# A change to a kernel

A Trainium2 kernel in Tile. Each change is traced through the code before it is run; then its result is given, and at the end why.

## The inputs

From the reference program:

~~~python
D_MODEL = 1024
BATCH = 1
SEQ = 256
DEPTH = 2
D_FF = 2816
DN_HEADS = 4
DN_HEAD_DIM = 128
DN_KEY_DIM = DN_HEADS * DN_HEAD_DIM
DN_VAL_DIM = DN_HEADS * DN_HEAD_DIM
DN_CONV = 4
DN_CHUNK = 64
CV_CHANNELS = 512
CV_KERNEL = 31
MLA_HEADS = 4
MLA_Q_LORA = 384
MLA_KV_LORA = 256
MLA_NOPE = 128
MLA_ROPE = 64
MLA_V = 128
ATTN_BLOCK = 128
ROPE_THETA = 10000.0
N_BRANCHES = 3
DEEPNORM_ALPHA = (2 * DEPTH) ** 0.25
DEEPNORM_BETA = (8 * DEPTH) ** -0.25
NORM_EPS = 1e-5
IN_SIZES = (DN_KEY_DIM, DN_KEY_DIM, DN_VAL_DIM, DN_VAL_DIM, DN_HEADS, DN_HEADS,
            2 * CV_CHANNELS, MLA_Q_LORA, MLA_KV_LORA, MLA_ROPE, N_BRANCHES * D_MODEL)
D_IN = sum(IN_SIZES)
DEPTH_2 = 1
D_MIX = D_MODEL
D_LRU = D_MIX // 2
D_ATTN = D_MIX - D_LRU
N_LRU_BLOCKS = 8
LRU_BLOCK = D_LRU // N_LRU_BLOCKS
CONV_WIDTH = 4
LRU_C = 8.0
N_HEADS = 8
HEAD_DIM = D_ATTN // N_HEADS
MOBA_BLOCK = 256
MOBA_TOPK = 3
Q_CHUNK = 32
REL_BUCKETS = 32
REL_MAX_DIST = 128
N_GROUPS = 4
EXPERTS_PER_GROUP = 8
def setup_inputs(seed=0):
    out = dict(first_inputs(seed))
    for name, value in second_inputs(seed + 1).items():
        if name != "x":
            out[name + "_2"] = value
    return out
def setup_inputs(seed=0):
    import zlib
    import numpy as np
    out = dict(_drawn_inputs(seed))
    spreads = {}
    factors = {'b_gate': 8.0,
     'dn_a_log': 3.704,
     'dn_norm_w': 27.286,
     'cv_glu_b': 8.0,
     'cv_dw_b': 8.0,
     'cv_ln_g': 8.0,
     'cv_ln_b': 8.0,
     'cv_b_pw2': 8.0,
     'mla_q_norm_w': 8.0,
     'mla_kv_norm_w': 8.0,
     'b_ada_2': 3.498,
     'conv_b_2': 6.182,
     'w_gate_a_2': 2.793,
     'b_gate_a_2': 55.992,
     'b_gate_x_2': 8.0,
     'norm_lru_g_2': 8.0,
     'norm_attn_g_2': 8.0,
     'ln1_b_2': 2.717,
     'b_router_group_2': 56.506,
     'b_router_expert_2': 54.953,
     'ln2_b_2': 2.76}
    for name, (base, spread) in spreads.items():
        noise = np.random.default_rng([zlib.crc32(name.encode()), seed]).standard_normal(out[name].shape)
        drawn = base * np.exp(spread * noise) if base else spread * noise
        out[name] = jnp.asarray(drawn.astype(out[name].dtype))
    for name, factor in factors.items():
        out[name] = (out[name] * factor).astype(out[name].dtype)
    return out
~~~

## The kernel

This version passes the check below. Parts that the changes do not touch are left out, as marked.

~~~python
import numpy as np
from contextlib import ExitStack
import concourse.bass as bass
import concourse.tile as tile
from concourse import mybir
F32 = mybir.dt.float32
F32R = mybir.dt.float32r
I32 = mybir.dt.int32
AF = mybir.ActivationFunctionType
OP = mybir.AluOpType
AX = mybir.AxisListType
PSUM = bass.MemoryType.PSUM
UNIT = 1024
# ... lines 14 to 29 left out
def rows(w, k):
# ... lines 31 to 38 left out
def a_units(lay, w, cols):
    nk = w.shape[0] // 128
    tiles = [[rows(w, k)[:, c:c + 128] for k in range(nk)] for c in cols]
    per = max(1, 8 // nk)
    for i in range(0, len(tiles), per):
        lay.add(sum(tiles[i:i + per], []))
def b_units(lay, w, c0, c1):
    nk, n = w.shape[0] // 128, c1 - c0
    per = UNIT // n
# ... lines 48 to 52 left out
    tiles = lambda c0, n: [c0 + 128 * i for i in range(n)]
# ... lines 54 to 94 left out
def conv_constants():
# ... lines 96 to 98 left out
    own = three(np.arange(128) + 30)
    before = np.zeros((128, 240))
# ... lines 101 to 128 left out
    lay.add([rows(router, k) for k in range(8)])
# ... lines 130 to 135 left out
    for _ in range(4):
# ... lines 137 to 156 left out
        self.tiles = tiles
# ... lines 158 to 161 left out
class K:
    def __init__(self, ctx, tc, ap):
        self.tc, self.nc, self.ap = tc, tc.nc, ap
        nc = self.nc
        P = lambda name, bufs, **k: ctx.enter_context(tc.tile_pool(name=name, bufs=bufs, **k))
        self.const = P("const", 1)
        self.raw_p = P("raw", 3)
        self.wh_p = P("wh", 6)
        self.wl_p = P("wl", 6)
# ... lines 171 to 173 left out
        self.bt = P("bt", 2)
# ... lines 175 to 183 left out
        self.ps = self.psums.enter_context(tc.tile_pool(name="ps", bufs=1, space=PSUM))
        self.next_unit = 0
# ... lines 186 to 194 left out
        nc.gpsimd.iota(self.down, pattern=[[-1, 32]], base=64, channel_multiplier=0,
                       allow_small_or_imprecise_dtypes=True)
        self.ones = self.const.tile([128, 1], F32, name="ones")
# ... lines 198 to 203 left out
    def mask(self, i):
# ... lines 205 to 209 left out
    def t1(self, name, dt=F32):
        return self.s1.tile([128, 256], dt, name=name, tag="s1")
    def sm(self, n, name):
        return self.tiny.tile([128, 16], F32, name=name, tag="tiny")[:, :n]
    def bank(self, tag):
        if tag == "acc":
            return self.sums.tile([128, 512], F32, name=tag)
        return self.ps.tile([128, 512], F32, name=tag, tag=tag, bufs=2)
    def unit(self, n=UNIT, where="w", times=None):
        nc, u = self.nc, self.next_unit
        self.next_unit += 1
        raw = self.raw_p.tile([128, UNIT], F32, name="raw")
# ... lines 222 to 231 left out
        if where == "w":
            wh = self.wh_p.tile([128, UNIT], F32R, name="wh")
            wl = self.wl_p.tile([128, UNIT], F32R, name="wl")
        elif where == "g":
            w = self.gt.tile([128, 2, UNIT], F32R, name="wg", tag="gate")
            wh, wl = w[:, 0], w[:, 1]
        else:
            wh, wl = (self.bt.tile([128, UNIT], F32R, name=n, tag=n) for n in ("bh", "bl"))
# ... lines 240 to 249 left out
    def mm3(self, out, a, b, start, stop, skip=False):
        nc = self.nc
        (ah, al), (bh, bl) = a, b
        nc.tensor.matmul(out, ah, bh, start=start, stop=False, skip_group_check=skip)
        nc.tensor.matmul(out, ah, bl, start=False, stop=False, skip_group_check=skip)
        return nc.tensor.matmul(out, al, bh, start=False, stop=stop, skip_group_check=skip)
# ... lines 256 to 258 left out
    def transposes(self, p, srcs):
        return [self.nc.tensor.transpose(p[:, 128 * j:128 * j + 128], s, self.ident) for j, s in enumerate(srcs)]
    def proj_a(self, xT, ncol, use, tag="gu", nk=8):
        for _ in self.gen_a(xT, ncol, use, tag, nk):
            pass
    def gen_a(self, xT, ncol, use, tag="gu", nk=8):
        xh, xl = xT
        per = max(1, 8 // nk)
        for c in range(0, ncol, 2):
            p = self.bank(tag).rearrange("p (j t) -> p j t", j=2)
            for j in range(2):
                if (c + j) % per == 0:
                    wh, wl = self.unit(min(per, ncol - c - j) * nk * 128)
# ... lines 272 to 277 left out
        for _ in self.gen_b(xT, n, use, tag, nk):
            pass
    def gen_b(self, xT, n, use, tag="gu", nk=8, where="w"):
        xh, xl = xT
        per = UNIT // n
        units = []
        for t in range(2):
            p = self.bank(tag)
            ts = slice(128 * t, 128 * t + 128)
            for k in range(nk):
                if t == 0 and k % per == 0:
                    units.append(self.unit(min(per, nk - k) * n, where[len(units) % len(where)]))
                wh, wl = units[k // per]
# ... lines 291 to 304 left out
        for _ in self.gen_out(xT, acc, nk, start, pat, times):
            pass
        return acc
    def gen_out(self, xT, acc, nk=8, start=False, pat="wwgwbwwg", times=None):
        xh, xl = xT
        units = [self.unit(where=pat[k], times=times) for k in range(nk)]
        for t in range(2):
# ... lines 312 to 314 left out
            for k in range(nk):
                wh, wl = units[k]
# ... lines 317 to 321 left out
    def ffn(self, xT, coef, part):
# ... lines 323 to 330 left out
        def gu(c, t, prev):
# ... lines 332 to 334 left out
            for d in range(8):
                if d == 4 and prev:
                    turn(*prev)
                wh, wl = units[c][d // 2]
# ... lines 339 to 354 left out
        def down(c, t):
# ... lines 356 to 358 left out
            for half in range(2):
                for k in range(2):
                    wh, wl = units[c][4 + k]
# ... lines 362 to 365 left out
        prev = None
        for u in seq + [(a, 0), (b, 0)]:
# ... lines 368 to 374 left out
            prev = u
        for _ in ada:
# ... lines 377 to 387 left out
        self.nc.sync.dma_start(t, bass.AP(tensor=src.tensor, offset=src.offset + row * n, ap=[[0, 128], [1, n]]))
        return t
    def rsqrt(self, out, in_, add, mul=1.0):
        nc, n = self.nc, in_.shape[-1]
        v = self.sm(n, "rsv")
        nc.vector.tensor_scalar(v, in_, mul, add, op0=OP.mult, op1=OP.add)
# ... lines 394 to 398 left out
        st = self.sm(12, "st").rearrange("p (a b) -> p a b", a=2)
# ... lines 400 to 429 left out
        for tr in self.turns:
# ... lines 431 to 439 left out
    def new_bT(self):
        return [self.bt.tile([128, 4, 256], F32R, name=n, tag=n) for n in ("bh", "bl")]
    def rope_tables(self):
# ... lines 443 to 445 left out
        nc.sync.dma_start(pos_i, bass.AP(tensor=src.tensor, offset=src.offset, ap=[[1, 128], [128, 2]]))
        pos = self.const.tile([128, 2], F32, name="pos")
# ... lines 448 to 450 left out
        nc.sync.dma_start(inv, bass.AP(tensor=src.tensor, offset=src.offset, ap=[[0, 128], [1, 32]]))
        self.cs = self.const.tile([128, 2, 2, 32], F32, name="cs")
# ... lines 453 to 479 left out
    def mixer1(self, l, xT, coef):
        nc = self.nc
        st = type("State", (), {})()
        st.l, st.xT = l, xT
        st.cols = self.const.tile([128, N_COLS], F32, name="cols", tag="cols", bufs=1)
        nc.sync.dma_start(st.cols, self.ap["mixcols"][l])
        st.row = self.bcast("mixrow", l, N_ROW, self.const, "row")
        st.half = self.const.tile([128, 28], F32, name="half", tag="half", bufs=1)
# ... lines 488 to 491 left out
        main, fill = self.delta(st), self.others(st)
        for _ in main:
            next(fill, None)
        for _ in fill:
# ... lines 496 to 508 left out
        self.proj_a(st.yT, 8, third, nk=4)
# ... lines 510 to 512 left out
        st.sml = []
        st.cq, st.ckv = self.new_bT(), self.new_bT()
# ... lines 515 to 550 left out
    def qkv(self, st):
        nc = self.nc
        st.ch = {}
        C = lambda i: st.cols[:, i:i + 1]
# ... lines 555 to 571 left out
    def delta(self, st):
# ... lines 573 to 619 left out
        st.scale_q = cq
        yield
        st.o = []
        S = None
        for t in range(2):
            ts = slice(128 * t, 128 * t + 128)
            c1 = lambda a, h: a[:, 4 * t + h:4 * t + h + 1]
            pg = self.bank("acc")
# ... lines 628 to 652 left out
            X, XT = self.ta("X"), self.ta("XT")
# ... lines 654 to 727 left out
        st.yT = self.new_bT()
# ... lines 729 to 745 left out
    def others(self, st):
        nc, xT, row = self.nc, st.xT, st.row
        C = lambda i: st.cols[:, i:i + 1]
# ... lines 749 to 819 left out
        st.gate = {}
        def gate(b):
            g = st.gate[b] = self.gt.tile([128, 8, 256], F32, name="gate", tag="gate")
# ... lines 823 to 828 left out
        for _ in conv():
# ... lines 830 to 834 left out
        def use_qr(t, p):
# ... lines 836 to 843 left out
            x1, x2 = r5[:, :, :32], r5[:, :, 32:]
# ... lines 845 to 856 left out
        yield from self.gen_b(st.cq, 256, use_qr, nk=3)
# ... lines 858 to 863 left out
        yield from self.gen_a(st.cq, 4, keep(qn), nk=3)
        yield from self.gen_a(st.ckv, 4, keep(kn), nk=2)
# ... lines 866 to 869 left out
        yield from self.gen_b(st.ckv, 512, use_v, nk=2)
# ... lines 871 to 881 left out
        yield from self.gen_a(oT, 8, first, nk=4)
# ... lines 883 to 888 left out
        yield from self.gen_a(ycT, 8, second, nk=4)
        st.z = []
# ... lines 891 to 898 left out
        yield from gate(0)
    def attention(self, st, qn, kn, vv, qrT, krT, oT, between):
        nc = self.nc
        sc = 192.0 ** -0.5
        neg = self.mask(M_NEG)
        for i in range(2):
# ... lines 905 to 907 left out
            qs = slice(128 * i, 128 * i + 128)
            m, nm, sums, rc = (self.sm(4, k) for k in ("mx", "nm", "sums", "rc"))
            banks = [self.bank("tr") for _ in range(nk)]
            P = [self.t2("P") for _ in range(nk)]
            sv, pv = [], []
            for h in range(4):
                s = banks[h * nk // 4][:, (h * w) % 512:(h * w) % 512 + w]
                sv.append(s)
                pv.append(P[h * nk // 4][:, (h * w) % 512:(h * w) % 512 + w])
# ... lines 917 to 919 left out
            for b, bk in enumerate(banks):
                v = bk.rearrange("p (h k) -> p h k", h=n)
                nc.vector.tensor_add(v[:, :, w - 128:], v[:, :, w - 128:], neg[:, None, :].to_broadcast([128, n, 128]))
                nc.vector.tensor_reduce(m[:, n * b:n * b + n], v, axis=AX.X, op=OP.max)
            nc.vector.tensor_scalar_mul(nm, m, -sc)
            for h in range(4):
                nc.scalar.activation(pv[h], sv[h], AF.Exp, scale=sc, bias=nm[:, h:h + 1], accum_out=sums[:, h:h + 1])
# ... lines 927 to 929 left out
            next(between, None)
            yield
            PT = []
            for kt in range(nk):
                pp = self.bank("tr")
                self.transposes(pp, [pv[h][:, 128 * kt:128 * kt + 128] for h in range(4)])
                t = self.t2("PT")
                nc.scalar.activation(t, pp, AF.Copy)
                PT.append(t)
            po = self.bank("tr")
            for h in range(4):
                hs = slice(128 * h, 128 * h + 128)
                for kt in range(nk):
                    nc.tensor.matmul(po[:, hs], vv[kt][:, hs], PT[kt][:, hs], start=kt == 0, stop=kt == nk - 1)
            self.split(oT[0][:, :, qs], oT[1][:, :, qs], po.rearrange("p (h q) -> p h q", h=4))
            next(between, None)
            yield
# ... lines 947 to 963 left out
    def ada(self, part):
# ... lines 965 to 967 left out
        if part == 3:
            cols = self.cols2 = self.const.tile([128, N_COLS2], F32, name="cols2", tag="cols", bufs=1)
# ... lines 970 to 976 left out
        c = [self.ta("c") for _ in range(2)]
        for k in range(2):
            nc.sync.dma_start(c[k], bass.AP(tensor=src.tensor, offset=src.offset + 512 * k, ap=[[0, 128], [1, 512]]))
            nc.scalar.activation(c[k], c[k], AF.Silu)
        for i in range(12):
            j = 12 * part + i
            for k in range(2):
                raw = self.ta("ada")
                nc.sync.dma_start(raw, self.ap["wada"][j][:, 512 * k:512 * k + 512])
                ins = nc.vector.scalar_tensor_tensor(raw, raw, 1.0, c[k], op0=OP.mult, op1=OP.mult,
                                                     accum_out=self.mod2[:, k, j:j + 1])
                self.after(ins, self.behind)
            if i % 4 != 2:
                yield
# ... lines 991 to 1000 left out
    def mod_rows(self, js, g=None):
        nc = self.nc
        if g is None:
            g = self.gt.tile([128, 8, 256], F32, name="mrow", tag="gate").rearrange("p a b -> p (a b)")
        out = []
        for n, j in enumerate(js):
            for half in range(2):
                p = self.bank("tr")
                for i in range(4):
                    col = self.mod[:, 8 * j + 4 * half + i:8 * j + 4 * half + i + 1]
                    nc.tensor.matmul(p[:, 128 * i:128 * i + 128], col.to_broadcast([128, 128]), self.ident,
                                     start=True, stop=True)
                nc.scalar.activation(g[:, 1024 * n + 512 * half:1024 * n + 512 * half + 512], p, AF.Copy)
            out.append(g[:, 1024 * n:1024 * n + 1024])
        return out
    def norm_mod(self, src, eps, gb, h, js, xT, rows=None, ready=None):
        nc = self.nc
        sc, sh = (self.mod[:, 8 * j:8 * j + 8] for j in js)
        if rows:
            rsc, rsh = self.mod_rows(js)
        kept = []
        def modulate(t, behind=None):
            for s, v in zip(half, kept[t]):
# ... lines 1024 to 1027 left out
        def lower(t, behind=None):
            for s, v in zip(half, kept[t]):
                ins = nc.gpsimd.tensor_tensor(out=rows[t][1][:, s], in0=v, in1=rows[t][0][:, s].bitcast(F32), op=OP.subtract)
                if behind:
                    self.after(ins, behind)
        def upper(t, behind=None):
            for s, v in zip(half, kept[t]):
                ins = nc.scalar.activation(rows[t][0][:, s], v, AF.Copy)
                if behind:
                    self.after(ins, behind)
        half = [slice(512 * k, 512 * k + 512) for k in range(2)]
        for t in range(2):
            if t and rows:
# ... lines 1041 to 1045 left out
            for s, xk, k in zip(half, x, range(2)):
                n = self.t2("n")
                nc.vector.scalar_tensor_tensor(n, xk, mu, gb[0][:, s], op0=OP.subtract, op1=OP.mult)
                nc.vector.scalar_tensor_tensor(h[t][:, s], n, rs, gb[1][:, s], op0=OP.mult, op1=OP.add,
                                               accum_out=s1[:, k:k + 1])
# ... lines 1051 to 1054 left out
            for s, k in zip(half, range(2)):
                nc.scalar.activation(jq, h[t][:, s], AF.Square, bias=w[:, 0:1], scale=1.0 / 32, accum_out=s2[:, k:k + 1])
# ... lines 1057 to 1059 left out
            ts = slice(128 * t, 128 * t + 128)
            vs = []
            whole = self.raw_p.tile([128, UNIT], F32, name="raw") if rows else None
            for s, k in zip(half, range(2)):
                v = whole[:, s] if rows else self.t2("v")
                nc.scalar.activation(v, h[t][:, s], AF.Identity, bias=w[:, 3:4], scale=w[:, 2:3])
                p = self.bank("tr")
# ... lines 1067 to 1079 left out
            if t and not rows:
                self.hold = [ends] * 2 + [None] * 2
            kept.append(vs)
            yield
        if not rows:
# ... lines 1085 to 1089 left out
    def mixer2(self, xT, h, ln):
        nc = self.nc
        cols = self.cols2
        C = lambda i: cols[:, i:i + 1]
# ... lines 1094 to 1096 left out
        def use_v(t, p):
            v = self.t2("vv")
            nc.scalar.activation(v, p, AF.Copy)
            vv.append(v)
        gv = self.gen_b(xT, 512, use_v, where="ppqq")
        next(gv)
        for g in (ln, gv):
            for _ in g:
                pass
        g1, = self.mod_rows((2,))
        bias = self.gt.tile([128, 8, 2, 128], F32, name="bias", tag="gate")
        nc.sync.dma_start(bias.rearrange("p a b c -> p (a b c)"), self.ap["relbias"])
        nc.vector.tensor_add(bias[:, :, 1], bias[:, :, 1], self.mask(M_NEG)[:, None, :].to_broadcast([128, 8, 128]))
        qT, kz = [], []
        def use_q(c, p):
            t = self.t2("qT")
            nc.scalar.activation(t, flat(p), AF.Copy)
            qT.extend([t[:, :256], t[:, 256:]])
        self.proj_a(xT, 4, use_q)
        def use_k(c, p):
            for j in range(2):
# ... lines 1118 to 1120 left out
                nc.scalar.activation(t[:64, :256], p[:64, j], AF.Copy)
                nc.scalar.activation(t[64:, 256:], p[64:, j], AF.Copy)
# ... lines 1123 to 1125 left out
        def use_x(c, p):
            o = self.t2("xc")
            for j in range(2):
                oj = o[:, 256 * j:256 * j + 256]
                w0 = D_CONV + 4 * (c + j)
                nc.vector.tensor_scalar(oj, p[:, j], C(w0 + 3), C(D_CB + c + j), op0=OP.mult, op1=OP.add)
                for s in (1, 2, 3):
                    nc.vector.scalar_tensor_tensor(oj[:, s:], p[:, j, :256 - s], C(w0 + 3 - s), oj[:, s:],
# ... lines 1134 to 1136 left out
        def gates():
            raw = self.raw_p.tile([128, UNIT], F32, name="raw")
            nc.sync.dma_start(raw, self.ap["wpk"][self.next_unit])
            self.next_unit += 1
            wg = [self.ta("wg") for _ in range(2)]
            for k in range(2):
                nc.scalar.activation(wg[k], raw[:, 512 * k:512 * k + 512], AF.Copy)
            for k, (lst, b0) in enumerate(((la, D_BA), (gi, D_BX))):
                for c in range(0, 4, 2):
                    p = self.bank("gu")
                    o = self.ta("rg")
                    for j in range(2):
                        js = slice(256 * j, 256 * j + 256)
                        nc.tensor.matmul(p[:, js], wg[k][:, 128 * (c + j):128 * (c + j) + 128], xc[c // 2][:, js],
                                         start=True, stop=True)
                        nc.scalar.activation(o[:, js], p[:, js], AF.Tanh, bias=hb[:, 4 * k + c + j:4 * k + c + j + 1], scale=0.5)
                        if k == 0:
                            nc.vector.tensor_scalar(o[:, js], o[:, js], 1.0, sp[:, c + j:c + j + 1], op0=OP.add, op1=OP.mult)
                    lst.append(o)
        hs = []
        def lru():
# ... lines 1158 to 1170 left out
            for i in range(2):
                nc.vector.tensor_mul(gi[i], gi[i], aa2[i])
                hl = self.ta("hl")
                for j in range(2):
                    js = slice(256 * j, 256 * j + 256)
# ... lines 1176 to 1180 left out
        def norms(sq, t, col):
            nc.tensor.matmul(pn[:, col:col + 1], sq, self.ones, start=True, stop=True)
            self.rsqrt(rs[:, col:col + 1], pn[:, col:col + 1], 1e-5, 1.0 / 512)
        def attention(i):
            nk = i + 1
            w = 128 * nk
            qs = slice(128 * i, 128 * i + 128)
            n = 4 // nk
            po = self.bank("acc").rearrange("p (c t) -> p c t", c=4)
            for hg in range(2):
                nm, sums, rc = self.sm(4, "nm"), self.sm(4, "sums"), self.sm(4, "rc")
                Ps, sv = [self.t2("P") for _ in range(nk)], []
                for b in range(nk):
                    bk = self.bank("tr")
# ... lines 1195 to 1201 left out
                    nc.vector.tensor_reduce(nm[:, n * b:n * b + n], v3(Ps[b]), axis=AX.X, op=OP.max, negate=True)
                for m in range(4):
                    Ph = Ps[m * nk // 4][:, (m * w) % 512:(m * w) % 512 + w]
                    nc.scalar.activation(Ph, Ph, AF.Exp, bias=nm[:, m:m + 1], accum_out=sums[:, m:m + 1])
# ... lines 1206 to 1209 left out
                yield
                PT = []
                for kt in range(nk):
                    pp = self.bank("tr")
                    self.transposes(pp, [sv[m][:, 128 * kt:128 * kt + 128] for m in range(4)])
                    t = self.t2("PT")
                    nc.scalar.activation(t, pp, AF.Copy)
                    PT.append(t)
                for m in range(4):
                    hh = 4 * hg + m
                    half = slice(64 * (m % 2), 64 * (m % 2) + 64)
                    for kt in range(nk):
                        nc.tensor.matmul(po[half, hh // 2], vv[kt][:, 64 * hh:64 * hh + 64],
                                         PT[kt][:, 128 * m:128 * m + 128], start=kt == 0, stop=kt == nk - 1)
            o = self.t2("oat")
            o4 = o.rearrange("p (c t) -> p c t", c=4)
            nc.scalar.activation(o, flat(po), AF.Copy)
# ... lines 1227 to 1233 left out
        def use_y(c, p):
# ... lines 1235 to 1238 left out
            self.gain(hs[i].rearrange("p (j t) -> p j t", j=2), c, D_NL, mT, slice(0, 256))
# ... lines 1240 to 1244 left out
        for g in (a0, x, a0, x, a0):
            next(g, None)
        gates()
        next(x, None)
        next(a1)
        lru()
        for g in (y, a1, y, a1, y):
            next(g, None)
# ... lines 1253 to 1258 left out
        def res(t, q):
            if q == 0:
                next(ga)
# ... lines 1262 to 1265 left out
                next(gl)
# ... lines 1267 to 1270 left out
    def gain(self, o, c, gcol, mT, ts):
        nc = self.nc
        for j in range(o.shape[1]):
            g = self.cols2[:, gcol + c + j:gcol + c + j + 1]
            nc.scalar.activation(mT[0][:, c + j, ts], o[:, j], AF.Copy, scale=g)
            nc.vector.scalar_tensor_tensor(mT[1][:, c + j, ts], o[:, j], g, mT[0][:, c + j, ts].bitcast(F32),
                                           op0=OP.mult, op1=OP.subtract)
    def cuts(self, tile):
        at = 0
        def cut(p, n):
            nonlocal at
# ... lines 1282 to 1284 left out
    def router(self, xT, late):
        nc, mo = self.nc, self.mo
# ... lines 1287 to 1298 left out
        raw = self.raw_p.tile([128, UNIT], F32, name="raw")
        nc.sync.dma_start(raw[:, :288], self.ap["wpk"][self.next_unit][:, :288])
        self.next_unit += 1
        wx = self.wh_p.tile([128, UNIT], F32R, name="wh")[:, :576].rearrange("p (k n) -> p k n", k=8)
        r3 = raw[:, :288].rearrange("p (k n) -> p k n", k=8)
        nc.scalar.activation(wx[:, :, :36], r3, AF.Copy)
        nc.vector.tensor_sub(wx[:, :, 36:], r3, wx[:, :, :36].bitcast(F32))
        p = self.bank("gu")[:72, :256]
# ... lines 1307 to 1309 left out
        lt = self.t1("lt")
        self.behind = nc.scalar.activation(lt[:72], p, AF.Identity, bias=rb[:72, :1])
        for _ in late:
            pass
        L = self.bank("tr")[:, :72].rearrange("p (t n) -> p t n", t=2)
# ... lines 1315 to 1318 left out
        def best(x, n):
            m, hot, place = new(1), new(n), new(1)
            nc.vector.tensor_reduce(m, x, axis=AX.X, op=OP.max)
            nc.vector.tensor_tensor(out=hot, in0=x, in1=wide(m, n), op=OP.is_equal)
            nc.vector.tensor_tensor(out=hot, in0=hot, in1=down[:, :, :n], op=OP.mult)
            nc.vector.tensor_reduce(place, hot, axis=AX.X, op=OP.max)
            nc.vector.tensor_tensor(out=hot, in0=hot, in1=wide(place, n), op=OP.is_equal)
            return m, hot
# ... lines 1327 to 1337 left out
        def weights():
            dg, gs, d, w1, w2, G, H = new(4), new(1), new(1), new(1), new(1), new(32), new(32)
            nc.vector.tensor_tensor(out=dg, in0=g4, in1=wide(mg, 4), op=OP.subtract)
            nc.scalar.activation(dg, dg, AF.Exp)
            nc.vector.tensor_reduce(gs, dg, axis=AX.X, op=OP.add)
            nc.vector.tensor_sub(d, m2, m1)
            nc.scalar.activation(d, d, AF.Exp)
            nc.vector.scalar_tensor_tensor(w1, d, 1.0, gs, op0=OP.add, op1=OP.mult)
            nc.vector.reciprocal(w1, w1)
            nc.vector.tensor_mul(w2, w1, d)
            nc.vector.tensor_tensor(out=G, in0=A, in1=wide(w1, 32), op=OP.mult)
            nc.vector.tensor_tensor(out=H, in0=B, in1=wide(w2, 32), op=OP.mult)
            nc.vector.tensor_add(G, G, H)
            gx = mo.tile([128, 2, 64], F32R, name="gx")
            self.split(gx[:, :, :32], gx[:, :, 32:], G)
            return gx
        return A, B, weights
    def moe(self, xT, rows, late, h):
        nc, tc = self.nc, self.tc
        self.stage.close()
        mo = self.mo = self.stage.enter_context(tc.tile_pool(name="mo", bufs=1))
        pool_ps = self.psums
        pool_ps.close()
        self.ps = pool_ps.enter_context(tc.tile_pool(name="ps1", bufs=1, space=PSUM))
        acc, g2 = self.opened
        own = self.gt.tile([128, 4, 512], F32, name="own", tag="gate")
        iota = own[:, 3]
        nc.gpsimd.iota(iota, pattern=[[1, 512]], base=0, channel_multiplier=0, allow_small_or_imprecise_dtypes=True)
        self.rw = own[:, 2]
        cut = self.cuts(own[:, 1])
        self.fold, ef, lo, one_f, S = cut(72, 36), cut(32, 32), cut(64, 4), cut(128, 32), cut(64, 32)
        cut = self.cuts(self.wl_p.tile([128, UNIT], F32R, name="wl"))
        before, ones, er, C, M, C2, act, before2, hot = (
            cut(p, n) for p, n in ((128, 128), (128, 128), (32, 32), (128, 66), (128, 128), (128, 128), (64, 4), (32, 64), (64, 128)))
        C, M, C2 = (a.rearrange("p (t e) -> p t e", t=2) for a in (C, M, C2))
        hot = hot.rearrange("p (c j) -> p c j", c=4)
        zeros = mo.tile([128, 128], F32R, name="zeros")
        nc.gpsimd.iota(ef, pattern=[[0, 32]], base=0, channel_multiplier=1, allow_small_or_imprecise_dtypes=True)
        nc.gpsimd.iota(lo, pattern=[[128, 4]], base=0, channel_multiplier=0, allow_small_or_imprecise_dtypes=True)
        nc.vector.tensor_sub(before, self.mask(M_UP), self.ident)
        nc.vector.tensor_scalar(ones, self.ident, 0.0, 1.0, op0=OP.mult, op1=OP.add)
        nc.vector.tensor_scalar_mul(zeros, self.ident, 0.0)
        nc.vector.memset(one_f, 1.0)
        nc.vector.tensor_copy(er, ef)
        nc.vector.tensor_scalar_mul(C[:, :, :1], self.ident[:, :2].unsqueeze(2), 0.0)
        A, B, weights = self.router(xT, late)
        dup = lambda a: a.unsqueeze(2).to_broadcast([128, 2, 2, 32])
        nc.vector.tensor_tensor(out=M.rearrange("p t (d e) -> p t d e", d=2)[:, :, 0], in0=A, in1=B, op=OP.add)
        nc.scalar.activation(M[:, :, 32:], M[:, :, :32].bitcast(F32), AF.Copy)
        for t in range(2):
            nc.vector.tensor_tensor_scan(C[:, t, 1:], one_f, M[:, t, :32].bitcast(F32), 0.0, op0=OP.mult, op1=OP.add)
        mm = nc.tensor.matmul
        pe = self.bank("gu")[:64, :4]
        for t in range(2):
            mm(pe[:, :2], M[:, t], ones[:, :2], start=t == 0, stop=t == 1)
# ... lines 1393 to 1405 stand in the diff
        nc.vector.tensor_scalar(t1, lo, 128.0, end, op0=OP.add, op1=OP.min)
        nc.vector.tensor_scalar_max(t2, lo, st)
        nc.vector.tensor_tensor(out=act, in0=t1, in1=t2, op=OP.is_gt)
        rank = self.bank("gu")
        nc.scalar.activation(before2.rearrange("p (a b) -> p a b", a=2), before[:32, None, :32].bitcast(F32).to_broadcast([32, 2, 32]), AF.Copy)
        mm(rank[:64, :4], before2, act[:32], start=True, stop=True)
        key = S[:, 16:20]
        nc.vector.scalar_tensor_tensor(key, act.bitcast(F32), 64.0, rank[:64, :4], op0=OP.mult, op1=OP.subtract)
        nc.vector.tensor_tensor(out=hot, in0=key.unsqueeze(2).to_broadcast([64, 4, 32]),
                                in1=self.down[:64, None, :].to_broadcast([64, 4, 32]), op=OP.is_equal)
        pl = self.bank("gu")[:32, :132]
        mm(pl[:, :128], er, hot[:32].rearrange("p c j -> p (c j)"), start=True, stop=True)
        mm(pl[:, 128:], ones[:32, :32], act[:32], start=True, stop=True)
        items = mo.tile([1, 8], I32, name="items")
        lists, count = pl[:1, :128].rearrange("p (c j) -> p c j", c=4), pl[:1, 128:]
        tmp = self.t1("list")
        R, n8 = tmp[:1, :136].rearrange("p (c j) -> p c j", c=4), tmp[:1, 136:144]
        six = self.t1("six")[:1, :128].rearrange("p (c j) -> p c j", c=4)
        nc.vector.tensor_scalar_mul(six, lists, 6.0)
        nc.vector.tensor_copy(items[:, 4:], six[:, :, 0])
        nc.vector.tensor_copy(items[:, :4], count)
        nc.vector.tensor_reduce(R[:, :, 33], six, axis=AX.X, op=OP.max)
        nc.vector.tensor_copy(n8[:, :4], count)
        nc.vector.tensor_copy(n8[:, 4:7], six[:, 1:, 0])
        nc.vector.tensor_scalar_add(n8[:, 7:], R[:, 3, 33:], 4.0)
        wide = lambda a: a.unsqueeze(2).to_broadcast([1, 4, 33])
        nc.vector.tensor_tensor(out=R[:, :, :33], in0=iota[:1, None, :33].to_broadcast([1, 4, 33]), in1=wide(n8[:, :4]),
                                op=OP.is_equal)
        nc.vector.tensor_tensor(out=R[:, :, :33], in0=R[:, :, :33], in1=wide(n8[:, 4:]), op=OP.mult)
        nc.vector.tensor_tensor(out=R[:, :, :32], in0=R[:, :, :32], in1=six, op=OP.add)
        table = mo.tile([1, 4, 34], I32, name="table")
        nc.vector.tensor_copy(table, R)
        pos = mo.tile([128, 2, 2], F32, name="pos")
        P = self.wl_p.tile([128, UNIT], F32R, name="wl").rearrange("p (t r) -> p t r", t=2)
# ... lines 1440 to 1507 stand in the diff
            return hh, hl
        def down(w, hT, y):
            for half in range(2):
                s = slice(512 * half, 512 * half + 512)
                for k in range(2):
                    ks = slice(128 * k, 128 * k + 128)
                    self.mm3(y[half], (hT[0][:, ks], hT[1][:, ks]), (w[k][0][:, s], w[k][1][:, s]), False, k == 1, True)
        def finish(c, y):
            yg = self.gt.tile([128, 2, 1024], F32, name="yg", tag="gate")[:, 0]
            for half in range(2):
                s = slice(512 * half, 512 * half + 512)
                nc.vector.tensor_mul(yg[:, s], y[half], g2[:, s])
            for t in range(2):
# ... lines 1521 to 1535 stand in the diff
                        with tc.issue_after(i.ins):
                            hT = turn()
                        if not j:
                            down(wd, hT, y)
# ... lines 1540 to 1547 stand in the diff
                finish(c - 1, y)
            sg = self.t1("sg")
            nc.scalar.activation(sg, g[:, :256], AF.Silu)
# ... lines 1551 to 1569 stand in the diff
                    nest.enter_context(tc.If(n > j))
                    prev, e = e, follow
                    follow = entry(flat, 34 * c + j + 1)
                    item(c, j, e, prev, follow, y)
        down(ahead, turn(), y)
        finish(3, y)
        return acc
    def opening(self, h):
        def ready(t):
            if t == 0:
                g2, = self.mod_rows((5,), self.const.tile([128, 1024], F32, name="g2", tag="cv", bufs=1))
                self.opened = self.acc_banks(), g2
            for t, half in (((0, 0), (0, 1), (1, 0)), ((1, 1),))[t]:
                ins = self.nc.tensor.matmul(self.opened[0][t][half], self.ident, h[t][:, 512 * half:512 * half + 512],
                                            start=True, stop=False, skip_group_check=True)
            return ins
        return ready
def body(ctx, tc, ap):
    k = K(ctx, tc, ap)
    nc = tc.nc
    xT = k.new_xT()
    for d in range(0, 8, 2):
        x2 = k.t2("x2").rearrange("p (a b) -> p a b", a=2)
        nc.scalar.dma_start(x2, ap["xT"][:, d:d + 2])
        k.split(xT[0][:, d:d + 2], xT[1][:, d:d + 2], x2)
    c1, e1 = 0.5 / ALPHA1, 1e-5 / (ALPHA1 * ALPHA1)
    for l in range(2):
        acc = k.ffn(xT, c1, 2 * l)
        xT = k.new_xT()
        k.layer_norm(acc, e1, "ln1", l, xT)
        acc = k.mixer1(l, xT, c1)
        xT = k.new_xT()
        k.layer_norm(acc, e1, "ln2", l, xT)
        acc = k.ffn(xT, c1, 2 * l + 1)
        if l == 0:
            xT = k.new_xT()
            k.layer_norm(acc, e1, "ln3", l, xT)
    hp = k.gt.tile([128, 2, 1024], F32, name="h", tag="gate")
    h = [hp[:, t] for t in range(2)]
    src = acc
# ... lines 1610 to 1612 left out
    next(ln)
    res = k.mixer2(xT, h, ln)
    xT = k.new_xT()
    rows = [[k.bt.tile([128, 1024], F32R, name=n, tag=n) for n in ("bh", "bl")] for _ in range(2)]
    late = k.norm_mod(res, e2, k.norm_rows("ln4", 0), h, (4, 3), xT, rows, k.opening(h))
    for _ in range(2):
        next(late)
    acc = k.moe(xT, rows, late, h)
    for t in range(2):
        k.norm_out(acc[t], e2, k.last_rows, t)
FIRST = ["w_in", "b_gate", "dn_conv_w", "dn_a_log", "dn_dt_bias", "dn_norm_w", "dn_w_o", "cv_glu_b", "cv_dw_w",
         "cv_dw_b", "cv_ln_g", "cv_ln_b", "cv_w_pw2", "cv_b_pw2", "mla_q_norm_w", "mla_w_uq", "mla_kv_norm_w",
         "mla_w_ukv", "mla_w_o", "w_out"]
def layout(I):
    lay = Layout()
    p2 = {n: I[n][0] for n in I if n.endswith("_2") and n not in ("c_2", "rel_bias_2")}
    per = [{n: I[n][l] for n in FIRST} for l in range(2)]
    for l in range(2):
        ffn_units(lay, I["ffn1_w_gate"][l], I["ffn1_w_up"][l], I["ffn1_w_down"][l])
        mixer_units(lay, per[l])
# ... lines 1633 to 1636 left out
    half = 32
    return {
        "wpk": lay.array(),
# ... lines 1640 to 1642 left out
        "inv_freq": (10000.0 ** (-np.arange(half) / half)).astype(np.float32),
# ... lines 1644 to 1647 left out
        "mixcols": np.stack([mixer_cols(p) for p in per]),
        "mixrow": np.stack([mixer_row(p) for p in per]),
# ... lines 1650 to 1657 left out
def kernel(**inputs):
# ... lines 1659 to 1661 left out
    arrays = layout({n: np.asarray(a) for n, a in inputs.items()})
    ap = {n: nc.dram_tensor(n, a.shape, mybir.dt.from_np(a.dtype), kind="ExternalInput").ap()
          for n, a in arrays.items()}
# ... lines 1665 to 1670 left out
~~~

## The check

Each version is built for the chip and then run in the instruction-level simulator with its race detector on. The run must end, and the outputs must be finite and agree with the reference within bounds. A version can fail by a data race, a semaphore race, a deadlock, NaN or inf, wrong values, a read of memory that it has not written, or a refusal by the build. The simulator fills memory that was never written with NaN and refuses most reads of bytes that still belong to an earlier tile. Tile gives a tile its slot at its first write; tiles of one tag take their slots in the order in which the code first writes them, while other ready work may be reordered; a deadlock over slots is found when the kernel is built.

## Change 1, to the kernel above

~~~diff
--- before.py
+++ after.py
@@ -1393,13 +1393,50 @@
         nc.scalar.activation(C2.rearrange("p t (d e) -> p t d e", d=2), C[:, :, None, :32].bitcast(F32).to_broadcast([128, 2, 2, 32]), AF.Copy)
         for t in range(2):
             mm(pe[:, 2:], C2[:, t], ones[:, :2], start=t == 0, stop=t == 1)
-        base = self.bank("tr")[:, :64].rearrange("p (t e) -> p t e", t=2)
+        base = self.bank("tr")[:, :96]
+        base = base, base[:, :64].rearrange("p (t e) -> p t e", t=2)
         for t in range(2):
-            mm(base[:, t], before, M[:, t, :32], start=True, stop=False)
+            mm(base[1][:, t], before, M[:, t, :32], start=True, stop=False)
             if t:
-                mm(base[:, t], ones, M[:, 0, :32], start=False, stop=False)
+                mm(base[1][:, t], ones, M[:, 0, :32], start=False, stop=False)
             for u in range(2):
-                mm(base[:, t], ones, C[:, u, :32], start=False, stop=u == 1)
+                mm(base[1][:, t], ones, C[:, u, :32], start=False, stop=u == 1)
+        upto = base[0][:1, 64:]
+        for t in range(2):
+            mm(upto, ones[:, :1], C[:, t, 1:], start=t == 0, stop=t == 1)
+        none = mo.tile([1, 34], F32, name="none")
+        nc.vector.scalar_tensor_tensor(none[:, :32], upto, 0.0, one_f[:1], op0=OP.is_equal, op1=OP.mult,
+                                       accum_out=none[:, 32:33])
+        opens = mo.tile([1, 1], I32, name="opens")
+        nc.vector.tensor_scalar_mul(opens, none[:, 32:33], 6.0)
+        u0 = self.next_unit
+        raws = 0
+        h = self.t1("h")
+        def load(e, q, edge=False):
+            nonlocal raws
+            if edge:
+                raw = mo.tile([128, UNIT], F32, name="raw", tag="edge", bufs=2)
+            else:
+                raws += 1
+                raw = self.raw_p.tile([128, UNIT], F32, name="raw") if raws % 5 < 3 else \
+                    mo.tile([128, UNIT], F32, name="raw", tag="raw", bufs=2)
+            nc.sync.dma_start(raw, self.ap["wpk"][bass.ds(e + (u0 + q), 1)].rearrange("a p f -> p (a f)"))
+            if q < 2:
+                wh, wl = ahead[q]
+            elif q < 4:
+                wh, wl = new_w()
+            else:
+                wh, wl = (self.bt.tile([128, UNIT], F32R, name=n, tag=n) for n in ("bh", "bl"))
+            nc.scalar.activation(wh, raw, AF.Copy)
+            nc.vector.tensor_sub(wl, raw, wh.bitcast(F32))
+            return wh, wl
+        new_w = lambda: (self.wh_p.tile([128, UNIT], F32R, name="wh"), self.wl_p.tile([128, UNIT], F32R, name="wl"))
+        ahead = [new_w() for _ in range(2)]
+        def entry(tile, i):
+            return nc.sync.value_load(tile[:1, i:i + 1], min_val=0, max_val=190)
+        e = entry(opens, 0)
+        for q in (0, 1):
+            load(e, q)
         st, end, t1, t2, act2 = S[:, 0:1], S[:, 1:2], S[:, 4:8], S[:, 8:12], S[:, 12:16]
         nc.vector.tensor_copy(st, pe[:, 2:3])
         nc.vector.tensor_add(end, st, pe[:, :1])
@@ -1440,68 +1477,59 @@
         jk = self.t1("jk")
         for t in range(2):
             for i, X in enumerate((A, B)):
-                nc.vector.scalar_tensor_tensor(jk[:, :32], base[:, t], 1.0, X[:, t], op0=OP.mult, op1=OP.mult,
+                nc.vector.scalar_tensor_tensor(jk[:, :32], base[1][:, t], 1.0, X[:, t], op0=OP.mult, op1=OP.mult,
                                                accum_out=pos[:, t, i:i + 1])
-            nc.vector.tensor_scalar(P[:, t], iota, pos[:, t, 0:1], None, op0=OP.is_equal)
-            nc.vector.scalar_tensor_tensor(P[:, t], iota, pos[:, t, 1:2], P[:, t].bitcast(F32), op0=OP.is_equal, op1=OP.add)
-        xs = [mo.tile([128, 8, 512], F32R, name="xs%d" % i) for i in range(2)]
-        for d in range(8):
-            ds = slice(128 * d, 128 * d + 128)
-            for i in range(2):
-                p = self.bank("gu" if i else "tr")
-                for t in range(2):
-                    mm(p, rows[t][i][:, ds], P[:, t], start=t == 0, stop=t == 1)
-                if i == 0:
-                    nc.scalar.activation(xs[i][:, d], p, AF.Copy)
-                else:
-                    nc.vector.tensor_copy(xs[i][:, d], p)
-        gx = weights()
-        own = own[:64]
-        pg = self.bank("gu")[:64]
-        for t in range(2):
-            mm(pg, gx[:, t], P[:, t], start=t == 0, stop=t == 1)
-        nc.vector.tensor_scalar(own[:, 0], iota[:64], st, None, op0=OP.is_ge)
-        nc.vector.scalar_tensor_tensor(own[:, 0], iota[:64], end, own[:, 0], op0=OP.is_lt, op1=OP.mult)
-        mine = self.wh_p.tile([128, UNIT], F32R, name="wh")[:64]
-        nc.vector.tensor_mul(mine[:, :512], own[:, 0], pg)
-        pi = self.bank("tr")[:, :128]
-        for c in range(4):
-            mm(pi[:, 32 * c:32 * c + 32], mine[:, 128 * c:128 * c + 128], hot[:, c], start=True, stop=True)
+        def places(s):
+            for t in range(2):
+                nc.vector.tensor_scalar(P[:, t, s], iota[:, s], pos[:, t, 0:1], None, op0=OP.is_equal)
+                nc.vector.scalar_tensor_tensor(P[:, t, s], iota[:, s], pos[:, t, 1:2], P[:, t, s].bitcast(F32),
+                                               op0=OP.is_equal, op1=OP.add)
+        def gather(xs, s, per, bank):
+            n = s.stop - s.start
+            for k in range(0, 8, per):
+                for i in range(2):
+                    p = bank()[:, :per * n].rearrange("p (d r) -> p d r", d=per)
+                    for d in range(per):
+                        for t in range(2):
+                            mm(p[:, d], rows[t][i][:, 128 * (k + d):128 * (k + d) + 128], P[:, t, s], start=t == 0, stop=t == 1)
+                    if i == 0:
+                        nc.scalar.activation(xs[i][:, k:k + per], p, AF.Copy)
+                    else:
+                        nc.vector.tensor_copy(xs[i][:, k:k + per], p)
+                    yield
+        x0, x1 = ([mo.tile([128, 8, n], F32R, name="xs%d_%d" % (i, n)) for i in range(2)] for n in (128, 384))
+        chunks = [x0] + [[x[:, :, 128 * c:128 * c + 128] for x in x1] for c in range(3)]
+        places(slice(0, 128))
+        tags = iter(("tr", "gu", "tr", "gu"))
+        for _ in gather(x0, slice(0, 128), 4, lambda: self.bank(next(tags))):
+            pass
+        places(slice(128, 512))
         gate = mo.tile([128, 128], F32, name="gate")
-        nc.vector.tensor_copy(gate, pi)
         PT = mo.tile([128, 4, 256], F32, name="PT")
-        for c in range(0, 4, 2):
-            p = self.bank("tr")
-            self.transposes(p, [P[:, t, 128 * (c + i):128 * (c + i) + 128].bitcast(F32) for i in range(2) for t in range(2)])
-            nc.scalar.activation(PT[:, c:c + 2], p.rearrange("p (c t) -> p c t", c=2), AF.Copy)
-        pool_ps.close()
+        def gates():
+            gx = weights()
+            mask = own[:64, 0]
+            nc.vector.tensor_scalar(mask, iota[:64], st, None, op0=OP.is_ge)
+            nc.vector.scalar_tensor_tensor(mask, iota[:64], end, mask, op0=OP.is_lt, op1=OP.mult)
+            pg = self.bank("tr")[:64]
+            for t in range(2):
+                mm(pg, gx[:, t], P[:, t], start=t == 0, stop=t == 1)
+            mine = self.wh_p.tile([128, UNIT], F32R, name="wh")[:64]
+            nc.vector.tensor_mul(mine[:, :512], mask, pg)
+            yield
+            pi = self.bank("tr")[:, :128]
+            for c in range(4):
+                mm(pi[:, 32 * c:32 * c + 32], mine[:, 128 * c:128 * c + 128], hot[:, c], start=True, stop=True)
+            nc.vector.tensor_copy(gate, pi)
+            yield
+            for c in range(0, 4, 2):
+                p = self.bank("tr")
+                self.transposes(p, [P[:, t, 128 * (c + i):128 * (c + i) + 128].bitcast(F32) for i in range(2) for t in range(2)])
+                nc.scalar.activation(PT[:, c:c + 2], p.rearrange("p (c t) -> p c t", c=2), AF.Copy)
+                yield
         self.last_rows = self.norm_rows("ln5", 0)
-        ps = self.ps = pool_ps.enter_context(tc.tile_pool(name="ps2", bufs=1, space=PSUM))
-        u0 = self.next_unit
-        raws = 0
-        h = self.t1("h")
-        def load(e, q, edge=False):
-            nonlocal raws
-            if edge:
-                raw = mo.tile([128, UNIT], F32, name="raw", tag="edge", bufs=2)
-            else:
-                raws += 1
-                raw = self.raw_p.tile([128, UNIT], F32, name="raw") if raws % 5 < 3 else \
-                    mo.tile([128, UNIT], F32, name="raw", tag="raw", bufs=2)
-            nc.sync.dma_start(raw, self.ap["wpk"][bass.ds(e + (u0 + q), 1)].rearrange("a p f -> p (a f)"))
-            if q < 2:
-                wh, wl = ahead[q]
-            elif q < 4:
-                wh, wl = new_w()
-            else:
-                wh, wl = (self.bt.tile([128, UNIT], F32R, name=n, tag=n) for n in ("bh", "bl"))
-            nc.scalar.activation(wh, raw, AF.Copy)
-            nc.vector.tensor_sub(wl, raw, wh.bitcast(F32))
-            return wh, wl
-        new_w = lambda: (self.wh_p.tile([128, UNIT], F32R, name="wh"), self.wl_p.tile([128, UNIT], F32R, name="wl"))
-        ahead = [new_w() for _ in range(2)]
         def turn():
-            p = ps.tile([128, 512], F32, name="tr", tag="tr")
+            p = self.ps.tile([128, 512], F32, name="tr", tag="tr")
             self.transposes(p, [h[:, :128], h[:, 128:]])
             hh, hl = self.t1("hh", F32R), self.t1("hl", F32R)
             self.split(hh, hl, p[:, :256])
@@ -1521,15 +1549,13 @@
                 for half in range(2):
                     mm(acc[t][half], PT[:, c, 128 * t:128 * t + 128], yg[:, 512 * half:512 * half + 512],
                        start=False, stop=c == 3, skip_group_check=True)
-        def entry(tile, i):
-            return nc.sync.value_load(tile[:1, i:i + 1], min_val=0, max_val=190)
-        def item(c, j, e, prev, follow, y):
+        def item(c, j, e, prev, follow, y, fill=()):
             if prev is not None and not j:
                 wd = [load(prev, q, True) for q in (4, 5)]
             w = ahead + [load(e, q) for q in (2, 3)]
             if j:
                 wd = [load(prev, q) for q in (4, 5)]
-            g = ps.tile([128, 512], F32, name="gu", tag="gu")
+            g = self.bank("gu") if fill else self.ps.tile([128, 512], F32, name="gu", tag="gu")
             for d in range(8):
                 if d == 4:
                     if prev is not None:
@@ -1540,8 +1566,9 @@
                     for q in (0, 1):
                         load(follow, q)
                 s = slice(512 * (d % 2), 512 * (d % 2) + 512)
-                cs = slice(128 * c, 128 * c + 128)
-                i = self.mm3(g, (xs[0][:, d, cs], xs[1][:, d, cs]), (w[d // 2][0][:, s], w[d // 2][1][:, s]), d == 0, d == 7)
+                i = self.mm3(g, (chunks[c][0][:, d], chunks[c][1][:, d]), (w[d // 2][0][:, s], w[d // 2][1][:, s]), d == 0, d == 7)
+                for f in fill:
+                    next(f, None)
             if j:
                 down(wd, hT, y)
             elif c:
@@ -1551,19 +1578,26 @@
             nc.vector.scalar_tensor_tensor(h, sg, gate[:, 32 * c + j:32 * c + j + 1], g[:, 256:], op0=OP.mult, op1=OP.mult)
         y = None
         flat = table.rearrange("p c j -> p (c j)")
-        e = entry(items, 4)
-        for q in (0, 1):
-            load(e, q)
         for c in range(4):
             prev = None
             if c:
                 prev = entry(flat, 34 * c - 1)
                 e = entry(items, 4 + c)
             follow = entry(flat, 34 * c + 1)
-            item(c, 0, e, prev, follow, y)
+            if c:
+                item(c, 0, e, prev, follow, y)
+            else:
+                rest = gather(x1, slice(128, 512), 1, lambda: self.bank("tr"))
+                fill = [gates(), rest, rest]
+                item(c, 0, e, prev, follow, y, fill)
+                for f in fill:
+                    for _ in f:
+                        pass
+                pool_ps.close()
+                ps = self.ps = pool_ps.enter_context(tc.tile_pool(name="ps2", bufs=1, space=PSUM))
             y = [ps.tile([128, 512], F32, name="y", tag="y", bufs=2) for _ in range(2)]
             for half in range(2):
-                mm(y[half], zeros, xs[0][:, 0], start=True, stop=True)
+                mm(y[half], zeros, x0[0][:, :4].rearrange("p a b -> p (a b)"), start=True, stop=True)
             n = nc.values_load(items[:1, c:c + 1], min_val=1, max_val=32)
             with ExitStack() as nest:
                 for j in range(1, 32):
~~~

### Trace

1. The diff in order.
 - `base`: the "tr" bank view widens from 64 to 96 columns and becomes a tuple. `upto` is columns 64:96 of partition 0.
 - New tiles `none` [1,34] F32 and `opens` [1,1] I32. `u0`, `raws`, `h`, `load`, `new_w`, `ahead`, `entry` move up, and units 0 and 1 are loaded from `opens`.
 - `pos` now reads `base[1]`.
 - `places` writes P by column range. `gather` replaces the one-loop gather. `xs` splits into `x0` (128 columns) and `x1` (384).
 - `gates()` is now a generator holding `weights`, `pg`, `pi` and PT. `last_rows` moves ahead of the close of ps1.
 - `turn` and `item` use `self.ps`, or `self.bank("gu")` when `fill` is given. The operands come from `chunks`.
 - Driver: item(0,0) runs with fills, then ps1 closes and ps2 opens. The `zeros` matmul takes its moving operand from `x0`.

2. `upto` shares a bank with `base`. The base groups are t=0: `before`, then `ones` with C[:,0] and C[:,1] (stop); t=1 has one more term, then stop. Only then does `mm(upto, ones[:, :1], C[:, t, 1:], start=t == 0, stop=t == 1)` run. Does its start damage `base`? The Trainium skill's PSUM page says that a first matmul clears written bits over the bank and quadrant, never the data, and every base group is already closed. PE matmuls complete in program order, and nothing accumulates onto `base` later. The values read by `jk` survive.

3. Shapes of `upto`. C comes from `cut(128, 66)`, viewed as 2 x 33, so `1:` gives 32 columns, and the output is [1,32]. The slice starts at an odd element, but `C[:, u, :32]` with u=1 starts at element 33, which is also odd and only needs 4-byte alignment. The moving size of 32 is even. The stationary operand has one column. No printed F32R matmul has that width (pl uses 32), and the Trainium skill states no minimum on stationary columns. A small doubt stays open here. C[:, :, 1:] is written by both scans before this point, and `ones` is written by `tensor_scalar`.

4. Is `opens` the same number as `items[4]`? Summing inclusive scans over all tokens gives the cumulative count up to each expert. `is_equal` 0 times `one_f` is 1 for each leading empty expert, and the accumulated sum is the index f of the first used expert. The `jk` line uses the same accumulate form. For chunk 0 the list holds experts with min(128,end) > max(0,st). Leading empty experts have end=0 and fail. Expert f has st=0 and end>0 and passes. So lists[0,0]=f, and both give 6f, at most 186, inside `max_val=190`. Counts are small integers, so the comparison is exact. `one_f[:1]` was set by memset, and `upto` is one PSUM input beside one SBUF input, which VectorE may take. `none[:, 32:33]` is written before `opens` reads it; column 33 is never read.

5. Early loads. `u0 = self.next_unit` follows the router's increment, and nothing printed between the old and new places increments it, so q=0,1 index the same units. Does sync stall on raw slots? raw_p has 3: two `whole` tiles of `norm_mod` and the router's raw. The router drains `late` before returning, so all three have their readers earlier in code. raws=1,2 take raw_p, 3,4 take mo "raw", 5,6 take raw_p. The old run had the same sequence. No cycle.

6. wl slots (6), the tightest change. The `before`/`hot` tile: 1, live until `pi`. `ahead`: 2 and 3. P: 4, live until the last x1 gather. Item(0,0) q=2,3: 5 and 6. That is exactly six. Is a seventh requested while `hot` or P lives? In item(0,0) prev is None, so no down units load, and `load(follow, q)` rewrites `ahead`. The next `new_w` belongs to j=1, after the fills are drained, when P and the cut tile are free. wh holds `ahead` (2), q=2,3 (2), then `mine`: five, with `wx` already read. Both fit.

7. bt slots. `rows` occupies both slots of "bh" and "bl" until the last gather. The first `load` with q>=4 is `wd` at j=1, or c=1 with prev. `rest` is exhausted before either, so there is no deadlock here.

8. PSUM. ps1 has gu 2 and tr 2 beside 4 acc banks. During item(0,0), g takes one gu and the fills only take tr. The g group stays open across the fills, but in another bank, so no start clears its bits. x0 gather: per=4, n=128, 512 columns, one bank; each d opens and closes its pair before the next start. x1: 384 columns. `tags` yields four names for (2 k-steps)(2 i) = 4 calls. If `L` is read by `weights` directly (its lines are omitted), it keeps one tr slot, leaving one for x0's two tr tiles in turn; `weights` comes before `pg`. That also works.

9. Run the fills. Trip d=0: g matmuls, then gates step one (weights, pg, mine), then x1 k=0 for i=0 and 1. d=1: `pi` and `gate`, x1 k=1. d=2,3: PT halves, x1 k=2,3. d=4: `load(follow)` after the four trips that read `ahead`, x1 k=4. d=7: x1 k=7. `rest` has 8 x 2 = 16 yields against 16 calls. The draining loop only ends generators. `gate` is written at d=1, before the `h` expression reads `gate[:, 32*c+j...]`. Item(0,0) reads only `x0` through `chunks[0]`, complete beforehand. x1 is complete before c=1.

10. P by ranges. `places(slice(0,128))` precedes the x0 gather and `places(slice(128,512))` precedes the `pg`, PT and x1 reads. `iota` is own[:,3], and `own[:64, 0]` is fresh scratch. `own` now lives until `mine`, while `last_rows` is requested before that. If it used the "gate" tag (lines omitted), would its DMA on sync block the loads that `own`'s readers need? `pg` follows only the d=0 matmuls, whose weights are `ahead[0]`, loaded earlier, and `mine` reads nothing that a q=2,3 load writes, though its `wh` slot is taken after theirs. So likely no cycle arises through those.

11. Pool swap. g is read by Silu and by the `h` expression inside item(0,0), then ps1 closes; ps2 takes tr 1, gu 1, y 2 = 4 banks. `turn` reads `self.ps`, reassigned before j=1. `ps` is bound at c=0 before `y`. The `zeros` matmul uses `x0[0][:, :4]`, 4 x 128 = 512 contiguous columns, finite and written, and gives 0.

12. Space. x0+x1 is 2*8*512*4 = 32 KiB, as before. `none` and `opens` add a few hundred bytes at most; the total cannot be formed because pools are omitted. Operand slices such as `x[:, :, 128*c:128*c+128]` then `[:, d]` give [128,128] with unit step.

13. Weighing. No certain fault was found. The riskiest accesses are the six wl tiles live at once, closed by the fills running out inside item(0,0), before j=1, and `opens` standing for `items[4]`, closed by the `act` condition. Residual doubts are the one-column F32R stationary operand, SBUF room, and where `last_rows` lives. The forecast is a pass.

Verdict before the run: it passes the check (chance of passing: 79 in 100).

### Result

The version passed the check.

## Why change 1 passed

A near version deadlocked:

~~~text
DeadlockException: Deadlock detected!
Tile xs0_14881 (needed by I-14986, InstActivation from kernel.py::1496) is waiting for a slot of tag 'xs0' (without tag= or offset=, a tile's tag is its name) of pool 'mo' (bufs=1); all of that tag's slots are held by xs0_14879.
Tile tr_14994 (needed by I-14995, InstMatmult from kernel.py::1522) is waiting for a slot of tag 'tr' (without tag= or offset=, a tile's tag is its name) of pool 'ps1' (bufs=2); all of that tag's slots are held by tr_14983, tr_14987.
[cut]
~~~

From that version to this one:

~~~diff
--- before.py
+++ after.py
@@ -1498,5 +1498,5 @@
                         nc.vector.tensor_copy(xs[i][:, k:k + per], p)
                     yield
-        x0, x1 = ([mo.tile([128, 8, n], F32R, name="xs%d" % i) for i in range(2)] for n in (128, 384))
+        x0, x1 = ([mo.tile([128, 8, n], F32R, name="xs%d_%d" % (i, n)) for i in range(2)] for n in (128, 384))
         chunks = [x0] + [[x[:, :, 128 * c:128 * c + 128] for x in x1] for c in range(3)]
         places(slice(0, 128))
~~~

The easiest place to break was the name of the gathered tiles. The change needs both sets alive together: `gather(x1, ...)` writes `x1` as fill inside `item(0,0)`, while that item still reads `x0` through `chunks[0]`. `x0[0]` is read again by `mm(y[half], zeros, x0[0][:, :4]...)` for c = 0 to 3, after `item(c, 0, ...)` has read `x1` for c = 1 to 3.

The rule, stated by the message, is that without `tag=` or `offset=` a tile's tag is its name; pool "mo" has `bufs=1`. The name `"xs%d_%d" % (i, n)` gives `xs0_128`, `xs1_128`, `xs0_384` and `xs1_384`: four tags with one slot each.

The near version used `"xs%d" % i`, so both widths shared `xs0` and `xs1`. Its message shows xs0_14881, needed by an activation, waiting on xs0_14879. These are likely `x1[0]` and `x0[0]`, the activation being `xs[i][:, k:k + per]` for the first x1 bank. `x0` could not be released before reads that follow the write of `x1`. The tr_14994 wait likely follows, because the blocked copy never drains its "tr" bank. The kernel before the change made one full-width `xs` per i, so no name was repeated.

The trace in hindsight. The forecast was right, but no step tested the tile names that decide the near version. Step 12 recounts 2*8*512*4 = 32 KiB correctly yet looks only at size and operand slices. Steps 9 and 11 list the reads that keep `x0` and `x1` alive together, without asking for slots.

Step 3 is false in "The slice starts at an odd element": within C that holds for t=0 (element 1), while t=1 starts at 33+1 = 34.

The passing run settles, for the checker, the one-column F32R operand, the SBUF room and the `last_rows` wait; it shows nothing of the chip. Steps 8 and 10 rested on left-out lines for `L` and for the tag of `last_rows`. Step 13 named the wl slots and `opens` as riskiest, both soundly closed.

To carry over. When a change splits one tile of a bufs=1 pool into several that live at once, without `tag=`, `offset=` or `bufs=` of their own, work out each tile's tag from its formatted name and check that no two overlapping lifetimes share one.
